# A change to a kernel

A Trainium2 kernel in raw Bass. Each change is traced through the code before it is run; then its result is given, and at the end why.

## The inputs

From the reference program:

~~~python
D_MODEL = 1024
BATCH = 1
SEQ = 512
DEPTH = 1
GRID_W = 64
CTX_LEN = 256
RMS_EPS = 1e-6
D_MIX = 2 * D_MODEL
HEAD_DIM = 64
SSD_WIDTH = D_MIX // 2
SSD_HEADS = SSD_WIDTH // HEAD_DIM
SSD_GROUPS = 4
SSD_HPG = SSD_HEADS // SSD_GROUPS
SSD_STATE = 128
SSD_CONV = 5
SSD_CHUNK = 128
SSD_CONV_DIM = SSD_WIDTH + 2 * SSD_GROUPS * SSD_STATE
HY_WIDTH = D_MIX - SSD_WIDTH
HY_HEADS = HY_WIDTH // HEAD_DIM
HY_ORDER = 2
HY_SHORT = 3
HY_EMB = 33
HY_BANDS = (HY_EMB - 1) // 2
HY_HIDDEN = 64
HY_TARGET = 1e-2
HY_FAST_DECAY = 0.3
HY_SLOW_DECAY = 1.5
HY_MAX_DECAY = math.log(HY_TARGET) / HY_FAST_DECAY
HY_MIN_DECAY = math.log(HY_TARGET) / HY_SLOW_DECAY
PEER_HEADS = 8
PEER_KEYS = 128
PEER_EXPERTS = PEER_KEYS * PEER_KEYS
PEER_TOPK = 16
PEER_DKEY = 256
PEER_BLOCK = 128
OFF_XBC = SSD_WIDTH
OFF_DT = OFF_XBC + SSD_CONV_DIM
OFF_HY = OFF_DT + 2 * SSD_HEADS
D_IN_PROJ = OFF_HY + (HY_ORDER + 1) * HY_WIDTH
DEPTH_2 = 2
N_EVEN = (DEPTH_2 + 1) // 2
N_ODD = DEPTH_2 // 2
def setup_inputs(seed=0):
    out = dict(first_inputs(seed))
    for name, value in second_inputs(seed + 1).items():
        if name != "x":
            out[name + "_2"] = value
    return out
def setup_inputs(seed=0):
    import zlib
    import numpy as np
    out = dict(_drawn_inputs(seed))
    spreads = {}
    factors = {'ssd_d': 2.803}
    for name, (base, spread) in spreads.items():
        noise = np.random.default_rng([zlib.crc32(name.encode()), seed]).standard_normal(out[name].shape)
        drawn = base * np.exp(spread * noise) if base else spread * noise
        out[name] = jnp.asarray(drawn.astype(out[name].dtype))
    for name, factor in factors.items():
        out[name] = (out[name] * factor).astype(out[name].dtype)
    return out
~~~

## The kernel

This version passes the check below. Parts that the changes do not touch are left out, as marked.

~~~python
import concourse.bass as bass
from concourse import mybir
from contextlib import ExitStack
import numpy as np
F32 = mybir.dt.float32
F32R = mybir.dt.float32r
U32 = mybir.dt.uint32
ALU = mybir.AluOpType
ACT = mybir.ActivationFunctionType
AX = mybir.AxisListType
NEG = -3.0e38
ALPHA = 4.0 ** 0.25
# ... lines 13 to 20 left out
    def on(self, who, *key):
        self.n[who] = self.n.get(who, 0) + 1
        self.mark(who, *key)
        return self.sem(who), 1
# ... lines 25 to 33 left out
    def at(self, *key):
        if self.dry and key not in self.place:
            return None, 0
        who, n = self.place[key]
        return self.sem(who), n
# ... lines 39 to 60 left out
    at, out = 0, {}
# ... lines 62 to 76 left out
class Program:
    def __init__(self, nc, T, ctx):
        self.nc, self.T = nc, T
        self.S = Signals(nc, ctx)
# ... lines 81 to 84 left out
        self.PS = [ctx.enter_context(nc.psum_tensor(f"ps{i}", [128, 512], F32)) for i in range(6)]
# ... lines 86 to 106 left out
        self.bank_of, self.before = {}, {}
# ... lines 108 to 114 left out
        at = self.top
# ... lines 116 to 118 left out
    def v(self, at, n):
        return self.A[:, at:at + n]
    def vr(self, at, n):
        if (at, n) not in self.rounded:
# ... lines 123 to 127 left out
        at, m = CST[name]
# ... lines 129 to 135 left out
    def pair(self, at, nt, w=512):
# ... lines 137 to 139 left out
        for i, use in enumerate(uses):
# ... lines 141 to 144 left out
        if use in self.before:
# ... lines 146 to 172 left out
        at, slot = self.mod_slot(u)
# ... lines 174 to 200 left out
        S = self.S
# ... lines 202 to 228 left out
        S = self.S
# ... lines 230 to 236 left out
        S = self.S
# ... lines 238 to 241 left out
        S = self.S
# ... lines 243 to 245 left out
        S = self.S
# ... lines 247 to 249 left out
        S = self.S
# ... lines 251 to 253 left out
        S, nt = self.S, len(srcs)
# ... lines 255 to 262 left out
        S, nt = self.S, len(dsts)
# ... lines 264 to 267 left out
        S = self.S
# ... lines 269 to 278 left out
        S = self.S
# ... lines 280 to 301 left out
        S = self.S
# ... lines 303 to 309 left out
        S = self.S
# ... lines 311 to 313 left out
        S = self.S
# ... lines 315 to 321 left out
        S = self.S
# ... lines 323 to 329 left out
        S = self.S
# ... lines 331 to 345 left out
        S = self.S
# ... lines 347 to 351 left out
        S = self.S
# ... lines 353 to 387 left out
        S = self.S
# ... lines 389 to 398 left out
        S = self.S
# ... lines 400 to 403 left out
        S = self.S
# ... lines 405 to 422 left out
        S = self.S
        t.wait_ge(*S.at("lo", u))
        at = self.wr0 + 2048 * (u % RW)
# ... lines 426 to 436 left out
    def softplus_a(self, a, x, e, tag):
        S = self.S
        a.activation(e, x, ACT.Abs).then_inc(*S.on("a"))
        a.wait_ge(*S.last("a"))
        a.activation(e, e, ACT.Exp, scale=-1.0).then_inc(*S.on("a", "softplus e", tag))
    def softplus_v(self, v, x, e, w, p, tag, parts=(0, 1, 2)):
        S = self.S
        on, last = S.on, S.last
# ... lines 445 to 466 left out
    def lay_first(self):
        self.top = self.base
        L = self.L1 = Area()
        L.CHX = self.al(4096)
        L.mark = self.top
        L.CHB, L.CHC = self.al(3072), self.al(2048)
        L.XTOK, L.BTOK, L.XDF, L.HS = self.al(6144), self.al(3072), self.al(4096), self.al(8192)
        L.WKB = self.al(2048)
        L.DT, L.AA, L.AC, L.DTE, L.ET, L.DW, L.S1, L.S2, L.S3 = (self.al(192) for _ in range(9))
        L.WDT = self.al(256)
        L.SCM, L.ROW, L.AL = self.al(256), self.al(1024), self.al(32)
        L.XN, L.XC, L.WK, L.SQ = L.HS, L.CHB, self.HX, L.HS
        self.top = L.mark
        L.XN2 = self.al(8192)
        self.top = L.AL + 32
        L.XR = [L.BTOK + 512 * k for k in range(6)] + [self.al(512), L.ROW]
        L.CBC, L.LATE, L.SUMS = 50472, (51496, 52584), 52520
        L.ACR, L.ACT = L.S1, L.XTOK + 4096
    def modmm_t(self, t, n, b, ks=range(8)):
        S, L = self.S, self.L1
# ... lines 487 to 500 left out
        S, L = self.S, self.L1
# ... lines 502 to 506 left out
        S, L = self.S, self.L1
# ... lines 508 to 510 left out
        at = L.ROW + 512 * (n % 2)
        v.tensor_copy(self.v(at, 512), self.PS[b][:, :]).then_inc(*S.on("v", "modrow", n))
    def modset_v(self, v, n, b):
        S = self.S
# ... lines 515 to 519 left out
        S = self.S
# ... lines 521 to 529 left out
        S, L = self.S, self.L1
# ... lines 531 to 550 left out
    def pre_a(self, a):
        S, L, T = self.S, self.L1, self.T
# ... lines 553 to 557 left out
        a.activation(self.v(L.AL, 32), self.prm("a_log", 0, 32), ACT.Exp).then_inc(*S.on("a", "a exp"))
# ... lines 559 to 585 left out
        S, L = self.S, self.L1
# ... lines 587 to 632 left out
        S, L = self.S, self.L1
        v.scalar_tensor_tensor(out=self.v(L.CHX + 512 * k, 512), in0=self.H(k), scalar=self.col(0, k), in1=r1, op0=ALU.mult, op1=ALU.mult).then_inc(*S.on("v", "scaled", "x", k))
    def pre_lo_v(self, v, k):
        S, L = self.S, self.L1
# ... lines 637 to 639 left out
        S, L, T = self.S, self.L1, self.T
# ... lines 641 to 660 left out
        S, L = self.S, self.L1
# ... lines 662 to 666 left out
        S, L, PS = self.S, self.L1, self.PS
# ... lines 668 to 717 left out
        L = self.L1
# ... lines 719 to 724 left out
        S = self.S
# ... lines 726 to 738 left out
        S, L = self.S, self.L1
        b, b2 = 4 + 2 * (o % 2), 5 + 2 * (o % 2)
        dst, w, at = (L.XTOK, 1024, 128 * o) if o < 8 else (L.BTOK, 512, 128 * (o - 8))
# ... lines 742 to 745 left out
    def conv_v(self, v):
        S, L, PS = self.S, self.L1, self.PS
        self.after(v, "v", "pre")
        PB, AB = L.WK, L.WK + 2 * 776
# ... lines 750 to 757 left out
        for o in range(16):
            if o != 14:
                self.weights_v(v, 8)
            if o == 14:
# ... lines 762 to 764 left out
                v.tensor_copy(self.v(L.ACR, 512).rearrange("p (c j x) -> p c j x", c=4, j=4),
                              self.v(L.AC, 128).rearrange("p (c x) -> p c x", c=4).unsqueeze(2).to_broadcast([128, 4, 4, 32])).then_inc(*S.on("v", "sums repeated"))
# ... lines 767 to 769 left out
                v.wait_ge(*S.at("to end exp"))
# ... lines 771 to 792 left out
            if o == 6:
                v.wait_ge(*S.at("a exp"))
# ... lines 795 to 798 left out
    def conv_a(self, a):
        S, L, PS = self.S, self.L1, self.PS
        self.after(a, "a", "pre")
        PB, AB = L.WK, L.WK + 2 * 776
        a.wait_ge(*S.at("xn stored"))
        for o in range(16):
# ... lines 805 to 824 left out
            if o == 13:
                a.wait_ge(*S.at("to end"))
                a.activation(self.v(L.ET, 192), PS[3][:, 0:192], ACT.Exp).then_inc(*S.on("a"))
                a.activation(self.v(L.DTE, 192), self.v(L.DTE, 192), ACT.Exp).then_inc(*S.on("a", "to end exp"))
# ... lines 829 to 836 left out
    def state_after(self, d, c):
        if c >= 4:
            last = (5, 4)[d]
            return self.L1.WK + 2048 if c != last else self.state(d, 0 if d == 0 else 3)
        return self.state(d, c + 1 if d == 0 else c - 1)
    def states_g(self, g):
        S, L = self.S, self.L1
# ... lines 844 to 857 left out
    def states_t(self, t):
        S, L = self.S, self.L1
        t.wait_ge(*S.at("conv in", 15))
        for n, (d, c) in enumerate(self.WALK):
# ... lines 862 to 868 left out
            if n == 1:
                t.wait_ge(*S.at("sums repeated"))
                for c in range(4):
                    m = self.tr(t, self.PS[7][:, 128 * c:128 * c + 128], self.v(L.ACR + 128 * c, 128))
                m.then_inc(*S.on("t", "sums turned"))
# ... lines 874 to 880 left out
    def states_v(self, v):
        S, L = self.S, self.L1
        self.after(v, "v", "conv")
        self.weights_v(v, 96)
        for n, (d, c) in enumerate(self.WALK):
# ... lines 886 to 901 left out
            if n == 7:
                v.wait_ge(*S.at("sums turned"))
# ... lines 904 to 911 left out
        L = self.L1
        for h in range(16):
            a.activation(self.v(dst + 1024 * c + 64 * h, 64), self.v(L.XTOK + 1024 * c + 64 * h, 64), ACT.Copy, scale=self.v(L.DT + 32 * c + 16 * d + h, 1)).then_inc(*self.S.on("a"))
        self.S.mark("a", key, c)
    def states_a(self, a):
        S, L = self.S, self.L1
        self.after(a, "a", "conv")
        self.weights_a(a, 96)
        for c in (0, 3, 2, 1):
            self.scaled_tokens_a(a, L.XDF, c, 0, "xdf")
        for c, n in ((0, 2), (3, 7)):
            a.wait_ge(*S.at("xw", n))
            a.wait_ge(*S.last("a"))
            self.scaled_tokens_a(a, L.XTOK, c, 1, "xd")
        self.end("a", "states")
    def prod_s(self, s):
        S, L = self.S, self.L1
        self.weights_s(s, 128)
        s.wait_ge(*S.at("xn stored"))
        s.wait_ge(*S.at("t", "end", "states"))
        for k in range(8):
            if k == 6:
                s.wait_ge(*S.at("modtr", 7))
            s.dma_start(self.v(L.XR[k], 512), self.xnd[:, 512 * k:512 * k + 512]).then_inc(*S.dma(f"xnr{k}", "xn back", k))
    SUMS = (3, 4, 5, 7)
    def prod_t(self, t):
        S, L, PS = self.S, self.L1, self.PS
        for o in range(8):
            g = o // 2
            if o == 0:
                t.wait_ge(*S.at("modrow", 6))
                t.wait_ge(*S.at("modset", 4))
                self.modtr_t(t, 6, 4)
                self.modmm_t(t, 7, 6)
            if o == 1:
                self.modtr_t(t, 7, 6)
            if o % 2 == 0:
                if g:
                    t.wait_ge(*S.at("cbm", g - 1))
                else:
                    t.wait_ge(*S.at("state", 9))
                for c in range(4):
                    m = t.matmul(PS[2][:, 128 * c:128 * c + 128], self.v(L.CHB + 768 * g + 128 * c, 128), self.v(L.CHC + 512 * g + 128 * c, 128), start=True, stop=True)
                m.then_inc(*S.on("t", "cb", g))
            for h in (2 * o, 2 * o + 1):
                for d in range(2):
                    n = 2 * h + d
                    if n == 0:
                        t.wait_ge(*S.at("sum rows"))
                    if n in (1, 2):
                        t.wait_ge(*S.at("modset", (6, 5)[n - 1]))
                    if n >= 4:
                        t.wait_ge(*S.at("decay", n - 4))
                        t.wait_ge(*S.at("decay min", n - 4))
                    rows = slice(32 * (n % 4), 32 * (n % 4) + 32)
                    one = self.cst("ident", 32 * (n % 4) + 16 * d + h, 1)[rows, :].to_broadcast([32, 128])
                    t.matmul(PS[self.SUMS[n % 4]][:, :], one, self.v(L.ACT, 512)[rows, :], start=True, stop=True).then_inc(*S.on("t", "sums", n))
                if h:
                    self.products_t(t, h - 1)
        self.products_t(t, 15)
    def products_t(self, t, h):
        S, L, PS = self.S, self.L1, self.PS
        o, hh = h // 2, h % 2
        if hh == 0 and o >= 2:
            t.wait_ge(*S.at("y", o - 2))
        if h == 0:
            for c in range(4):
                t.wait_ge(*S.at("xdf", c))
                t.wait_ge(*S.at("xd", c))
        for d in range(2):
            t.wait_ge(*S.at("queries", 2 * h + d))
            t.wait_ge(*S.at("weights", 2 * h + d))
        for c in range(4):
            out = PS[o % 2][64 * hh:64 * hh + 64, 128 * c:128 * c + 128]
            for d in range(2):
                i = (2 * h + d) % 4
                t.matmul(out, self.v((L.XDF, L.XTOK)[d] + 1024 * c + 64 * h, 64), self.v(L.WK + 2048 + 512 * i + 128 * c, 128), start=d == 0, stop=False)
                m = t.matmul(out, self.v(self.state(d, c) + 64 * h, 64), self.v(L.WK + 512 * i + 128 * c, 128), start=False, stop=d == 1)
        m.then_inc(*S.on("t", "products", h))
    def prod_a(self, a):
        S, L, PS = self.S, self.L1, self.PS
# ... lines 993 to 1007 stand in the diff
            if k == 6:
                a.wait_ge(*S.at("queries", 31))
            self.part_hi(a, self.v(L.XR[k], 512), L.XN2 + 512 * k, 512, "xn hi", k)
    def prod_v(self, v):
        S, L, PS = self.S, self.L1, self.PS
        self.after(v, "v", "states")
        self.weights_v(v, 32)
        self.modset_v(v, 6, 4)
        for o in range(8):
            g = o // 2
            if o == 1:
                self.modset_v(v, 7, 6)
            if o % 2 == 0:
                v.wait_ge(*S.at("cb", g))
                if g >= 2:
                    v.wait_ge(*S.at("weights", 8 * (g - 2) + 6))
                    v.wait_ge(*S.at("weights", 8 * (g - 2) + 7))
                for d in range(2):
                    cb = self.v(L.WKB + 1024 * (g % 2) + 512 * d, 512).rearrange("p (c t) -> p c t", c=4)
                    v.tensor_tensor(cb, PS[2][:, :].rearrange("p (c t) -> p c t", c=4),
                                    self.cst(("triF", "triB")[d]).unsqueeze(1).to_broadcast([128, 4, 128]), ALU.mult).then_inc(*S.on("v", "cbm d", g, d))
                S.mark("v", "cbm", g)
            for h in (2 * o, 2 * o + 1):
# ... lines 1031 to 1037 stand in the diff
                        v.tensor_scalar(self.v(dm + 128 * c, 128), PS[self.SUMS[n % 4]][:, 128 * c:128 * c + 128], self.v(L.AC + 32 * c + 16 * d + h, 1), 0.0,
                                        ALU.subtract, ALU.min).then_inc(*S.on("v"))
                    S.mark("v", "decay min", n)
                    if d:
                        v.wait_ge(*S.at("decay exp", n))
                        v.tensor_tensor(self.v(dm, 512), self.v(dm, 512), self.v(L.WKB + 1024 * (g % 2) + 512, 512), ALU.mult).then_inc(*S.on("v", "weights", n))
                if h == 0:
                    self.modrow_v(v, 7, 6)
                if h and h % 2 == 0:
                    self.y_v(v, h // 2 - 1)
        v.wait_ge(*S.at("queries", 31))
        for k in (0, 1):
            self.gate_lo(v, "v", k)
        v.wait_ge(*S.at("products", 15))
        for k in (2, 3):
            self.gate_lo(v, "v", k)
        self.y_v(v, 7)
        for k in (5, 6):
            self.gate_lo(v, "v", k)
    def y_v(self, v, o):
        S, L = self.S, self.L1
        y = self.v(L.CHX + 512 * o, 512)
        v.wait_ge(*S.at("products", 2 * o + 1))
        v.scalar_tensor_tensor(out=y, in0=y, scalar=self.prm("ssd_d", o), in1=self.PS[o % 2][:, :], op0=ALU.mult, op1=ALU.add).then_inc(*S.on("v", "y", o))
    def prod_g(self, g):
        S, L = self.S, self.L1
        self.after(g, "g", "states")
        self.weights_g(g, 32)
        for o in range(8):
            q = o // 2
            for n in range(4 * o, 4 * o + 4):
                ea, dm = self.v(L.WK + 512 * (n % 4), 512), self.v(L.WK + 2048 + 512 * (n % 4), 512)
                g.wait_ge(*S.at("decay", n))
                g.tensor_tensor(ea, ea, self.v(L.CHC + 512 * q, 512), ALU.mult).then_inc(*S.on("g", "queries", n))
                if n % 2 == 0:
                    g.wait_ge(*S.at("cbm", q))
                    g.wait_ge(*S.at("decay exp", n))
                    g.tensor_tensor(dm, dm, self.v(L.WKB + 1024 * (q % 2), 512), ALU.mult).then_inc(*S.on("g", "weights", n))
        g.wait_ge(*S.at("products", 15))
        for k in (4, 7):
            self.gate_lo(g, "g", k)
    def late_half(self, n):
        return self.L1.LATE[n % 2]
    def late_load(self, a, n):
        a.dma_start(self.v(self.late_half(n), 512), self.T["w_late"][n]).then_inc(*self.S.dma(f"late{n % 2}", "late load", n))
    def late_a(self, a, step):
        S, L = self.S, self.L1
        if step == 0:
            for k in range(8):
                a.wait_ge(*S.at("xn lo", k))
            a.dma_start(self.v(L.CBC, 1024), self.T["c_row"]).then_inc(*S.dma("crow", "c row"))
            for n in range(2):
                self.late_load(a, n)
        elif step == 1:
            a.wait_ge(*S.at("c row"))
            a.activation(self.v(L.CBC, 1024), self.v(L.CBC, 1024), ACT.Silu).then_inc(*S.on("a", "silu row"))
        else:
            for n in (2 * step - 4, 2 * step - 3):
                x = self.v(self.late_half(n), 512)
                a.wait_ge(*S.at("late product", n))
                a.activation(x, x, ACT.Copy, accum_out=self.v(L.SUMS + 16 * (n % 2) + n // 2, 1)).then_inc(*S.on("a", "late sum", n))
                if n < 30:
                    a.wait_ge(*S.at("late sum", n))
                    self.late_load(a, n + 2)
    def late_g(self, g, step):
        S, L = self.S, self.L1
        if step == 0:
            g.wait_ge(*S.at("silu row"))
        for n in (2 * step, 2 * step + 1):
            x = self.v(self.late_half(n), 512)
            g.wait_ge(*S.at("late load", n))
            g.tensor_tensor(x, x, self.v(L.CBC + 512 * (n % 2), 512), ALU.mult).then_inc(*S.on("g", "late product", n))
    def late_v(self, v):
        S, L = self.S, self.L1
        m, one, two = self.v(self.MOD + 32, 16), self.v(L.SUMS, 16), self.v(L.SUMS + 16, 16)
        v.wait_ge(*S.at("late sum", 31))
        v.tensor_tensor(m, one, two, ALU.add).then_inc(*S.on("v"))
        v.wait_ge(*S.last("v"))
        v.tensor_tensor(m, m, self.prm("b_mod", 32, 16), ALU.add).then_inc(*S.on("v", "late rows"))
        v.wait_ge(*S.last("v"))
        self.modcol_v(v, 2, 32, "norm2")
    def gate_s(self, s):
        S, L = self.S, self.L1
# ... lines 1121 to 1123 left out
        S, L = self.S, self.L1
        e.wait_ge(*S.at("xn hi", k))
        self.part_lo(e, who, self.v(L.XR[k], 512), L.XN2 + 512 * k, L.XN2 + 4096 + 512 * k, 512, "xn lo", k)
    def gate_norm_t(self, t, q):
        if q >= 2:
            t.wait_ge(*self.S.at("ms", ("ssd", q - 2)))
        self.rms_t(t, 2, 512, self.L1.WK + 1024, ("ssd", q), 4 + q % 2)
    def gate_t(self, t):
        S, L, PS = self.S, self.L1, self.PS
        for o in range(8):
# ... lines 1134 to 1137 left out
            elif o == 3:
                t.wait_ge(*S.at("decay", 30))
                t.wait_ge(*S.at("decay min", 30))
# ... lines 1141 to 1147 left out
    def gate_a(self, a):
        S, L, PS = self.S, self.L1, self.PS
        for o in range(9):
            q = o // 2
            if o < 8:
# ... lines 1153 to 1156 left out
                a.activation(self.v(L.WK + 512 * (o % 2), 512), PS[o % 4][:, :], ACT.Silu).then_inc(*S.on("a", "z", o))
# ... lines 1158 to 1160 left out
            if o % 2:
                if q:
                    a.wait_ge(*S.at("sqsum", ("ssd", q - 1), 1))
                self.rms_a(a, [self.v(L.CHX + 512 * i, 512) for i in (o - 1, o)], 512, L.WK + 1024, ("ssd", q), [("gated", o - 1), ("gated", o)])
            elif 0 < o < 8:
                self.rstd_a(a, self.v(L.WK + 2048 + 512 * ((q - 1) % 2), 512), ("ssd", q - 1))
# ... lines 1167 to 1169 left out
    def gate_v(self, v):
        S, L = self.S, self.L1
        for o in range(8):
# ... lines 1173 to 1175 left out
            v.tensor_tensor(y, y, self.v(L.WK + 512 * (o % 2), 512), ALU.mult).then_inc(*S.on("v", "gated", o))
# ... lines 1177 to 1183 left out
    def gate_r(self, q):
        return self.v(self.L1.WK + 2048 + 512 * (q % 2), 512)
# ... lines 1186 to 1188 left out
        S, L = self.S, self.L1
# ... lines 1190 to 1199 left out
    def lay_hyena(self):
        self.top = self.L1.mark + 8192
        L = self.L2 = Area()
        L.OS, L.HF, L.YF = self.L1.CHX, self.L1.mark, self.L1.mark + 4096
        L.VC, L.UT = self.al(4096), self.al(4096)
        L.WK, L.XP = self.al(1028), self.al(2048)
        L.TB, L.K1, more = self.al(2560), self.al(4096), self.al(1536)
        L.KW, L.M, L.H2 = self.al(2048), self.al(1536), self.al(512)
        L.DEC, L.W3 = self.HX, self.HX + 2048
        L.ZP, L.W12 = L.KW, L.KW + 1536
        L.h, L.kk = self.v(L.KW + 1024, 512), self.v(L.KW + 512, 512)
        L.hs = self.v(L.H2, 512)
        L.a, L.b, L.sm = (self.v(L.W3 + 512 * i, 512) for i in range(3))
        tiles = lambda at: [self.v(at + 512 * i, 512) for i in range(4)]
        L.KS = [(tiles(at), tiles(at + 2048)) for at in (L.OS, L.K1)]
        L.U = [L.YF, L.KW]
        L.X, L.V = [tiles(at) for at in L.U], tiles(L.YF + 2048)
        L.UO = [self.v(more + 512 * i, 512) for i in range(2)]
        L.KO = [[self.v(more + 1024, 512), self.v(L.M, 512)], [self.v(L.M + 512 * i, 512) for i in (1, 2)]]
        L.ST = self.al(64)
# ... lines 1220 to 1225 left out
        L.norm = (0, 1, 2, 3)
        L.parts = [(L.HF + 512 * k, L.OS + 512 * k) for k in range(8)]
# ... lines 1228 to 1234 left out
        S, L = self.S, self.L2
# ... lines 1236 to 1239 left out
        S, L = self.S, self.L2
# ... lines 1241 to 1256 left out
        S, L = self.S, self.L2
# ... lines 1258 to 1260 left out
        S, L, T = self.S, self.L2, self.T
# ... lines 1262 to 1266 left out
        S, L, PS = self.S, self.L2, self.PS
# ... lines 1268 to 1280 left out
        S, L = self.S, self.L2
# ... lines 1282 to 1291 left out
        S, L = self.S, self.L2
# ... lines 1293 to 1295 left out
    def short_v(self, v):
        S, L = self.S, self.L2
        for i in range(2):
            for at in (0, 513):
                v.memset(self.v(L.WK + 514 * i + at, 1), 0.0).then_inc(*S.on("v"))
        v.wait_ge(*S.last("v"))
        for o in range(24):
# ... lines 1303 to 1309 left out
            dst, p = self.short_out(o), L.WK + 514 * (o % 2)
# ... lines 1311 to 1327 left out
        L = self.L2
        return self.v(L.VC + 512 * o if o < 8 else L.XP + 512 * (o % 4), 512)
    def short_a(self, a):
        S, L, T = self.S, self.L2, self.T
        for o in range(24):
# ... lines 1333 to 1336 left out
            a.activation(self.v(L.WK + 514 * (o % 2) + 1, 512), self.PS[o % 3][:, :], ACT.Copy).then_inc(*S.on("a"))
# ... lines 1338 to 1351 left out
    def load_filter(self, a, r):
        S, L, T = self.S, self.L2, self.T
# ... lines 1354 to 1361 left out
        a.dma_start(self.v(L.DEC, 2048).rearrange("p (n c) -> p n c", n=4),
                    T["decay"].rearrange("(n p) c -> p n c", p=128)[:, :, 512 * half:512 * half + 512]).then_inc(*S.dma("dec", "filter decay", r))
    def short_g(self, g):
        S, L = self.S, self.L2
# ... lines 1366 to 1374 left out
    def filters_t(self, t, r):
        S, L = self.S, self.L2
        t.wait_ge(*S.at("filter sums", r))
# ... lines 1378 to 1384 left out
    def sums_v(self, v, r):
        S, L = self.S, self.L2
# ... lines 1387 to 1389 left out
        S.mark("v", "filter sums", r)
# ... lines 1391 to 1396 left out
        S = self.S
# ... lines 1398 to 1404 left out
    def filters_v(self, v, r, ids):
        S, L = self.S, self.L2
        v.wait_ge(*S.at("filter decay", r))
# ... lines 1408 to 1423 left out
        at = 1024 + 256 * (r - 2) + 128 * part if minus else 256 * r + 128 * part
# ... lines 1425 to 1428 left out
        S, L = self.S, self.L2
# ... lines 1430 to 1445 left out
        S, L = self.S, self.L2
# ... lines 1447 to 1458 left out
        return j, ALU.subtract if (i in (2, 3) if f == 0 else i in (0, 3)) else ALU.add
    def filter_sums(self, e, who, r, f):
        S, L = self.S, self.L2
# ... lines 1462 to 1471 left out
        S, L = self.S, self.L2
# ... lines 1473 to 1478 left out
        S, L = self.S, self.L2
# ... lines 1480 to 1491 left out
        S, L = self.S, self.L2
        both = [[x[2 * h:2 * h + 2] for x in (L.X[f], L.KS[r % 2][f], L.V)] for h in range(2)]
# ... lines 1494 to 1511 left out
        S, L = self.S, self.L2
# ... lines 1513 to 1518 left out
        S, L = self.S, self.L2
# ... lines 1520 to 1525 left out
        S, L = self.S, self.L2
# ... lines 1527 to 1535 left out
        S, L = self.S, self.L2
# ... lines 1537 to 1546 left out
        S, L = self.S, self.L2
# ... lines 1548 to 1558 left out
        S, L = self.S, self.L2
# ... lines 1560 to 1575 left out
    def turn2_a(self, a, o):
        S, L = self.S, self.L2
        vv, w = self.v(L.VC + 512 * o, 512), self.v(L.WK + 512 * (o % 2), 512)
# ... lines 1579 to 1582 left out
    def turn2_t(self, t, o):
        S, L = self.S, self.L2
        ps = self.bank_t(t, "ut", o)
        t.wait_ge(*S.at("u placed", o))
        for nt in range(4):
            m = self.tr(t, ps[:, 128 * nt:128 * nt + 128], self.v(L.WK + 512 * (o % 2) + 128 * nt, 128))
        m.then_inc(*S.on("t", "u turned", 1, o))
    def turned_a(self, a, o):
        S, L = self.S, self.L2
# ... lines 1592 to 1596 left out
        S, L = self.S, self.L2
# ... lines 1598 to 1604 left out
        S, L = self.S, self.L2
# ... lines 1606 to 1612 left out
        S, L = self.S, self.L2
# ... lines 1614 to 1621 left out
        S, L = self.S, self.L2
# ... lines 1623 to 1625 left out
        S, L = self.S, self.L2
# ... lines 1627 to 1630 left out
        S, L = self.S, self.L2
# ... lines 1632 to 1636 left out
        S, L = self.S, self.L2
# ... lines 1638 to 1644 left out
        S, L = self.S, self.L2
# ... lines 1646 to 1650 left out
        S, L, T = self.S, self.L2, self.T
# ... lines 1652 to 1667 left out
        return tuple(self.vr(at, 512) for at in self.L2.parts[k])
    def long_t(self, t):
        S, L = self.S, self.L2
# ... lines 1671 to 1720 left out
        S, L = self.S, self.L2
# ... lines 1722 to 1772 left out
        S, L = self.S, self.L2
# ... lines 1774 to 1830 left out
        S, L = self.S, self.L2
# ... lines 1832 to 1843 left out
        L = self.L3 = Area()
        L.THREE = 70
        L.HN = self.HR
        self.top = L.HN + 8192
        L.XT, L.ROWS, L.ACC = self.al(1024), self.al(6144), self.al(1024)
# ... lines 1849 to 2013 left out
    def topk_a(self, a):
# ... lines 2015 to 2030 left out
        for c in range(UT):
# ... lines 2032 to 2037 left out
            if c in self.EXP:
                a.wait_ge(*S.at("below", self.EXP[c]))
                a.activation(gg, gg, ACT.Exp).then_inc(*S.on("a", "gate exp", self.EXP[c]))
# ... lines 2041 to 2079 left out
    def topk_v(self, v):
# ... lines 2081 to 2101 left out
        for tt in range(4):
# ... lines 2103 to 2146 left out
            v.wait_ge(*S.at("gate exp", tt))
# ... lines 2148 to 2475 left out
    def lay_ffn(self):
# ... lines 2477 to 2481 left out
        L.WK, L.TR = L.SX, L.HID + 512 * 14
# ... lines 2483 to 2583 left out
    def ffn_t(self, t, i, tag):
# ... lines 2585 to 2596 left out
        self.back_t(t, i, hidden, 22, [("hidden lo", i, k) for k in range(22)], L.WK)
# ... lines 2598 to 2647 left out
    def ffn_a(self, a, i, parts):
# ... lines 2649 to 2689 left out
        self.back_a(a, i, 22, L.WK)
# ... lines 2691 to 2815 left out
    def ffn_g(self, g, i, parts):
# ... lines 2817 to 2825 left out
        self.back_g(g, i, 22, L.WK)
# ... lines 2827 to 2913 left out
    def lay_even(self):
# ... lines 2915 to 2917 left out
        L.WK, L.PW, L.SM = self.al(1536), self.al(1030), self.al(64)
# ... lines 2919 to 2960 left out
    def even_t(self, t):
# ... lines 2962 to 3009 left out
        self.back_t(t, 1, self.pair(self.HR, 8), 8, None, L.WK, start=3)
# ... lines 3011 to 3053 left out
    def even_a(self, a):
# ... lines 3055 to 3073 left out
        a.activation(ym, r, ACT.Exp).then_inc(*on("a"))
# ... lines 3075 to 3080 left out
        a.activation(G(2), G(2), ACT.Exp, scale=-1.0).then_inc(*on("a", "forget exp"))
# ... lines 3082 to 3098 left out
        a.activation(self.v(L.EMC, 16), self.v(L.EMC, 16), ACT.Exp, scale=-1.0).then_inc(*on("a", "least divisors"))
# ... lines 3100 to 3102 left out
        for o in range(10):
# ... lines 3104 to 3107 left out
            for n in (2 * o - 4, 2 * o - 3) if o >= 2 else ():
                d = self.v(L.DW + 512 * (n % 4), 512 - 128 * (n % 4))
                a.wait_ge(*S.at("gap", n))
                a.activation(d, d, ACT.Exp, scale=-1.0).then_inc(*on("a", "decays", n))
# ... lines 3112 to 3121 left out
        self.back_a(a, 1, 8, L.WK)
# ... lines 3123 to 3130 left out
    def even_v(self, v):
# ... lines 3132 to 3157 left out
        v.wait_ge(*S.at("forget exp"))
# ... lines 3159 to 3229 left out
    def even_g(self, g):
# ... lines 3231 to 3235 left out
        self.back_g(g, 1, 8, L.WK)
        self.ln_g(g, 1, self.HR)
        self.end("g", "even")
    def lay_odd(self):
# ... lines 3240 to 3242 left out
        L.WK, L.PW, L.PC = self.al(1536), self.al(1026), self.al(32)
# ... lines 3244 to 3264 left out
        L.SQ, L.WIDE, L.ST = L.YM, L.YM + 2048, L.WK
# ... lines 3266 to 3362 left out
    def rwkv_a(self, a):
# ... lines 3364 to 3396 left out
        a.activation(e2, cu, ACT.Exp).then_inc(*on("a", "cum exp"))
# ... lines 3398 to 3400 left out
        a.activation(lw, lw, ACT.Exp).then_inc(*on("a", "cum before exp"))
        a.wait_ge(*S.at("ends"))
        a.activation(e2, cu, ACT.Exp, scale=-1.0).then_inc(*on("a", "cum exp neg"))
# ... lines 3404 to 3411 left out
    def rwkv_v(self, v):
# ... lines 3413 to 3441 left out
        for c in range(4):
            s = slice(512 * c, 512 * c + 512)
            v.wait_ge(*S.at("out", "lora w", c))
            v.tensor_scalar(lw[:, s], lw[:, s], float(-np.exp(-0.5)), None, ALU.mult).then_inc(*on("v"))
# ... lines 3446 to 3458 left out
        v.wait_ge(*S.at("cum exp"))
# ... lines 3460 to 3468 left out
        v.wait_ge(*S.at("cum before exp"))
# ... lines 3470 to 3473 left out
        v.wait_ge(*S.at("cum exp neg"))
# ... lines 3475 to 3840 left out
    def gla_a(self, a, s):
# ... lines 3842 to 3844 left out
        if s == 2:
# ... lines 3846 to 3848 left out
            a.activation(e1, e1, ACT.Exp, scale=-1.0).then_inc(*on("a", "gla exp"))
        elif s == 4:
            a.wait_ge(*S.at("gla exp 1"))
# ... lines 3852 to 3855 left out
        elif s == 6:
            a.wait_ge(*S.at("gla cum"))
            a.activation(e1, bc, ACT.Exp).then_inc(*on("a", "gla cum exp"))
            a.wait_ge(*S.at("gtok v", 3))
            a.activation(e2, bc, ACT.Exp, scale=-1.0).then_inc(*on("a", "gla cum exp neg"))
        elif s == 8:
            a.wait_ge(*S.at("gla left"))
            a.activation(e1, e1, ACT.Exp).then_inc(*on("a", "gla left exp"))
# ... lines 3864 to 3888 left out
    def gla_v(self, v, s):
# ... lines 3890 to 3899 left out
        elif s in (3, 4):
            if s == 3:
                v.wait_ge(*S.at("gla exp"))
                v.tensor_scalar(e1, e1, 1.0, None, ALU.add).then_inc(*on("v", "gla exp 1"))
# ... lines 3904 to 3917 left out
        elif s == 7:
            v.wait_ge(*S.at("gla cum exp"))
# ... lines 3920 to 3924 left out
        elif s == 9:
            v.wait_ge(*S.at("linear back", "k"))
            v.wait_ge(*S.at("gla left exp"))
# ... lines 3928 to 4222 left out
def constants():
# ... lines 4224 to 4250 left out
    decay = np.exp(-tl * deltas[None, :]).astype(f)
    decay = np.ascontiguousarray(decay.reshape(128, 4, 1024).transpose(1, 0, 2)).reshape(512, 1024)
    decay[0] *= 0.5
    return cst, dft, zpos, decay
def lay_out(I):
# ... lines 4256 to 4278 left out
    cst, dft, zpos, decay = constants()
    w_in = I["w_in"][0]
    kp = lambda w: np.ascontiguousarray(w.reshape(-1, 128, w.shape[1]).transpose(1, 0, 2)).reshape(128, -1)
    out = {
        "prm": np.ascontiguousarray(prm), "cst": cst, "dft": dft, "zpos": zpos, "decay": decay,
# ... lines 4284 to 4330 left out
~~~

## The check

Each version is built for the chip and then run in the instruction-level simulator with its race detector on. The run must end, and the outputs must be finite and agree with the reference within bounds. A version can fail by a data race, a semaphore race, a deadlock, NaN or inf, wrong values, a read of memory that it has not written, or a refusal by the build. The simulator fills memory that was never written with NaN and refuses most reads of bytes that still belong to an earlier tile. The race detector takes semaphore waits and drains, with what follows from them, as order. Queue order serves between TensorE's matmuls and transposes, except in the row-tile case below; on another engine it does not order a compute instruction's write after an earlier compute instruction's read, whatever the distance. It also counts as data races, when nothing orders them, two engines on one PSUM bank and 32-partition quadrant, reads included; two matmuls from different row tiles of one tiling mode into one bank and quadrant; and two Pool instructions in which different Q7 cores both read or both write the same 16 partitions, the cores being counted from each operand's start partition. A wait on an engine's compute instruction covers its earlier compute instructions. Most reads of SBUF or PSUM bytes last written under another tensor's name are refused, padding included.

## Change 1, to the kernel above

~~~diff
--- before.py
+++ after.py
@@ -993,15 +993,16 @@
         self.after(a, "a", "states")
         self.weights_a(a, 32)
         a.activation(self.stat(4)[:, 0:1], self.cst("one1"), ACT.Exp).then_inc(*S.on("a"))
-        for o in range(8):
-            for n in range(4 * o, 4 * o + 4):
-                ea, dm = self.v(L.WK + 512 * (n % 4), 512), self.v(L.WK + 2048 + 512 * (n % 4), 512)
+        for n in range(33):
+            if n < 32:
                 a.wait_ge(*S.at("sums", n))
                 if n >= 4:
                     a.wait_ge(*S.at("products", n // 2 - 2))
-                a.activation(ea, PS[self.SUMS[n % 4]][:, :], ACT.Exp).then_inc(*S.on("a", "decay", n))
-                a.wait_ge(*S.at("decay min", n))
-                a.activation(dm, dm, ACT.Exp).then_inc(*S.on("a", "decay exp", n))
+                a.activation(self.v(L.WK + 512 * (n % 4), 512), PS[self.SUMS[n % 4]][:, :], ACT.Exp).then_inc(*S.on("a", "decay", n))
+            if n:
+                dm = self.v(L.WK + 2048 + 512 * ((n - 1) % 4), 512)
+                a.wait_ge(*S.at("decay min", n - 1))
+                a.activation(dm, dm, ACT.Exp).then_inc(*S.on("a", "decay exp", n - 1))
         a.wait_ge(*S.at("cb", 3))
         for k in range(8):
             a.wait_ge(*S.at("xn back", k))
@@ -1031,7 +1032,7 @@
                 for d in range(2):
                     n = 2 * h + d
                     dm = L.WK + 2048 + 512 * (n % 4)
-                    v.wait_ge(*S.at("decay", n))
+                    v.wait_ge(*S.at("sums", n))
                     if n >= 4:
                         v.wait_ge(*S.at("products", h - 2))
                     for c in range(4):
~~~

### Trace

1. The diff, hunk by hunk.
- Hunk 1, `prod_a` on ScalarE: the loop is skewed by one trip. Trip n issues the Exp of `PS[self.SUMS[n % 4]]` into `L.WK + 512 * (n % 4)` ("decay", n), then the in-place Exp of slot `L.WK + 2048 + 512 * ((n - 1) % 4)` ("decay exp", n - 1). It touches the order of increments on the "a" semaphore, banks 3, 4, 5, 7 and eight SBUF slots of 512.
- Hunk 2, `prod_v` on VectorE: the wait before the four `tensor_scalar` reads of `PS[self.SUMS[n % 4]]` goes from ("decay", n) on the "a" semaphore to ("sums", n) on the "t" semaphore.

2. Hunk 1, indices. Trip 0 issues decay 0 only (bank 3, slot 0). Trip 1 issues decay 1 (bank 4, slot 1), then decay exp 0 at `L.WK + 2048`. Trip 16 issues decay 16 (bank 3, slot 0) after ("products", 6), then decay exp 15 at `L.WK + 2048 + 1536`. Trip 31 issues decay 31 (bank 7) and decay exp 30. Trip 32 issues decay exp 31 only. Each key is marked once for 0..31, with the same operands as before: 64 activations before and 64 after. `S.at` looks up the recorded place of a key, so the wait values follow the new order. No instruction, operand or space is added.

3. Hunk 1, can the new order close a cycle? ScalarE now needs ("sums", n) and ("products", n // 2 - 2) before it issues decay exp n - 1.
- TensorE order: sums 0, 1; sums 2, 3, products 0; sums 4, 5, products 1; in general sums 2h, 2h+1, products h - 1.
- Products h needs queries and weights 2h and 2h+1. Weights 2h+1 needs decay exp 2h+1, now issued in trip 2h+2, behind ("sums", 2h+2) and ("products", h - 1). Both stand before products h in the TensorE queue.
- Sums 2h+2 needs decay and decay min 2h - 2, which come from earlier trips.
- VectorE at n = 1 waits for decay exp 1, issued in trip 2, which needs sums 2. Sums 2 waits for `("modset", 5)`; sums 1 already waited for `("modset", 6)`, issued at the head of `prod_v`. The place of modset 5 is left out; `prod_v` issues only 6 and 7, so it does not stand behind the n = 1 trip there.
- `modrow_v(v, 7, 6)` follows weights 1; `modtr_t(t, 7, 6)` stands at o = 1, after sums 3 and products 0, so nothing in trip 2 depends on it.
- The last trips: products 15 needs weights 31, which needs decay exp 31 in trip 32, which needs decay min 31, which needs sums 31 and products 13. All precede products 15.
- GpSimd at even n waits for decay exp n in trip n + 1, which needs sums n + 1, issued directly after sums n. Queries n + 1 stands behind it and is needed inside the loops only by products n / 2.

The printed lines hold no cycle.

4. Hunk 1, slot reuse on ScalarE. Decay n overwrites the slot of n - 4, last read by products (n - 4) // 2; `a.wait_ge(*S.at("products", n // 2 - 2))` is kept, and that products call waited for queries n - 4. Decay exp n - 1 works in place behind `a.wait_ge(*S.at("decay min", n - 1))`, a mark on the last of VectorE's four writes, and VectorE waited for products h - 2 before writing. Decay n and its neighbour decay exp n - 1 use different slots. Both reuses are ordered.

5. Hunk 2, is the data ready for VectorE? The matmul carries `.then_inc(*S.on("t", "sums", n))` itself, so `v.wait_ge(*S.at("sums", n))` orders the read after the write of the bank. The next write of that bank, sums n + 4, still waits for both `("decay", n)` and `("decay min", n)`. TensorE against either reader is covered.

6. Hunk 2, what orders the two readers against each other? Trip n = 0, bank `PS[3]`:
- ScalarE: `a.wait_ge(*S.at("sums", 0))`, then an Exp reading `PS[3][:, :]`, all 128 partitions and 512 columns.
- VectorE: `v.wait_ge(*S.at("sums", 0))`, then four `tensor_scalar` reading `PS[3][:, 128 * c:128 * c + 128]`, all 128 partitions.

Both read the same bank in all four quadrants. The removed wait on ("decay", 0) put the VectorE reads after the completed ScalarE read. What VectorE waits for before n = 0 is now `self.after(v, "v", "states")`, `weights_v`, `modset_v(v, 6, 4)`, ("cb", 0) and ("sums", 0). Sums 1 waits for modset 6, and ("cb", 0) precedes sums 0 on TensorE. The bodies of the first three are left out. In the other direction, ScalarE waits for ("decay min", 0) only in trip 1, after decay 0 is issued, so decay 0 is not ordered after the VectorE reads. The printed lines leave the pair without order.

7. Does a transitive wait close other trips?
- n = 1, bank 4: VectorE adds only ("sums", 1), which follows modset 6 on TensorE and no "decay" key. Decay 1 is issued before the wait on decay min 0. Unordered, and this trip depends on no line left out between n = 0 and n = 1.
- n = 2, bank 5: VectorE has waited for ("decay exp", 1), which in the new order is issued after decay 2. The check lets a wait on an engine's compute instruction cover its earlier compute instructions, so decay 2 is covered. The same holds for every even n from 2.
- n = 3, bank 7: the latest ScalarE knowledge is decay exp 1 (after decay 2); ("sums", 3) adds nothing later. Decay 3 is issued in trip 3 after a wait on decay min 1 only. Unordered.
- n = 17, bank 4: VectorE knows decay exp 15, which covers decay 16. ("sums", 17) gives decay 13; ("products", 6) gives decay exp 13, which covers decay 14. Decay 17 is not covered.
- n = 31, bank 7: VectorE knows decay exp 29, which covers decay 30 and no further.

Every odd n, and n = 0 by the printed lines, has two engines reading one bank with no semaphore path either way.

8. Are two reads a fault? The Trainium skill, "PSUM — Partial Sum Buffer", states that two engines on one bank and quadrant at once raise a collision error, a ScalarE read with a VectorE read included, and whether or not the columns are the same. The check counts this pair as a data race, reads included.

9. Weighing. The build meets no new operand or space, steps 3 and 4 find no cycle and no unordered slot reuse, and the arithmetic is unchanged. The unordered ScalarE and VectorE reads of one PSUM bank are a property of the waits and so hold on every schedule. The version is expected to fail with a data race, most likely on `PS[3]` at n = 0 and at the latest on `PS[4]` at n = 1.

Verdict before the run: it fails with a data race (chance of passing: 3 in 100).

### Result

The version failed with a data race.

~~~text
PsumBankConflict: PSUM bank conflict (core 0): DVE READ(ps3) and the earlier Activation READ(ps3) both use PSUM bank 3, partitions 0-31, and nothing orders them: the earlier instruction is Activation instruction #230 and engine DVE is only synchronized with Activation instructions through #228.
Prior Instruction I-36597 : ACT Activation wait:S[s_t]>=105 out=[dt.float32@A_49_set+12368:[[53100, 128], [1, 512]]] in=[dt.float32@ps3_set:[[512, 128], [1, 512]], 0, 1, 0] func=ActivationFunctionType.Exp  update:S[s_a]++1
Current Instruction I-27175 : DVE TensorScalarPtr wait:S[s_t]>=105 out=[dt.float32@A_49_set+14416:[[53100, 128], [1, 128]]] in=[dt.float32@ps3_set:[[512, 128], [1, 128]], dt.float32@A_49_set+49616:[[53100, 128], [1, 1]], 0] op0=AluOpType.subtract reverse0=False op1=AluOpType.min reverse1=False apply_transpose=False is_tensor_scalar_addr=False is_scalar_tensor_tensor=False is_tensor_tensor_scan=False negate_second_output=False  update:S[s_v]++1
~~~

## Trying a fix

Step 6 found this fault. Activation #230 is decay 0; the DVE TensorScalarPtr is the first decay min 0 instruction. Both wait for S[s_t]>=105 and read ps3, but DVE knows Activation only through #228. Restoring the decay wait also covers step 7's odd trips.

~~~diff
--- before.py
+++ after.py
@@ -1033,5 +1033,5 @@
                     n = 2 * h + d
                     dm = L.WK + 2048 + 512 * (n % 4)
-                    v.wait_ge(*S.at("sums", n))
+                    v.wait_ge(*S.at("decay", n))
                     if n >= 4:
                         v.wait_ge(*S.at("products", h - 2))
~~~

Each VectorE read of a sums bank now follows the completed ScalarE Exp of that bank, while the skewed ScalarE loop stays. Decay n is issued before decay exp n - 1 and needs only sums n, products n // 2 - 2 and earlier decay min keys, so no printed cycle appears. The remaining risk is a left-out line, such as the place of modset 5 or a wait that relied on the old Exp order. Chance of passing: 93 in 100.

The patched version passed the check.

The pass confirms that the restored wait closes the race and that the skewed ScalarE loop ends without a deadlock; the patched version was not run on a chip. The patch cures the fault: VectorE reads each sums bank after the Exp of that bank has completed. It gives up the second hunk, so these subtractions can no longer start before that Exp completes. The risk named for left-out lines did not show.

## Why change 1 failed

The deciding rule is in the message and in the Trainium skill, "PSUM — Partial Sum Buffer": two engines may not use one bank and quadrant at once, reads against reads included. Before the change, `v.wait_ge(*S.at("decay", n))` protected these reads, since VectorE started after the Exp had completed. By that page a chip would be harmed too, with error status 1004 and wrong values read where the two overlap (not run).

The trace in hindsight. The trace's forecast was right. Steps 6 and 8 decided it, and they hold. Step 6 rested on the left-out bodies of `after`, `weights_v` and `modset_v`; the message settles that doubt, since it finds nothing that orders the pair. Step 3 rested on the left-out place of ("modset", 5); the patched version keeps the skewed loop and passed, which settles the cycle question and the slot reuse of step 4 for the check. The unordered odd trips of step 7 hold by the code but were not reached; the restored wait closes them too.

To carry over. When a wait before a PSUM read is moved from another reader's signal to the matmul's signal, list every engine that reads that bank in the same quadrant and find an order by waits or drains between the readers in every trip; here the first trip and the two parities are the cases that differ. On trn2 two engines reading one bank and quadrant at once collide even though neither writes.
